# Two-layer trunk: gated convolution, memory attention, and top-k sparse attention

A Trainium2 kernel in Tile, and a series of changes to it. Each change is traced through the code, then its result is given.

The kernel keeps the transposed activations in SBUF as a high and a low F32R part (`xhi`, `xlo`) and forms each projection from three matmul products accumulated in PSUM; `split_w` loads and splits the weights. Layer A computes gated units, a 31-tap causal convolution on the scalar and vector engines at low priority, memory attention and gates, and stores intermediates in DRAM before `out_group` and a layer norm. Layer B computes indexer scores, finds a per-row top-256 threshold by bisection on float bits, then runs memory attention, masked attention, the output projection and a layer norm. Pools are opened and closed as a stack on two sides of SBUF, and the tiles of one tag rotate through `bufs` slots. The framework derives all semaphore waits from the tile accesses, and a slot passes on after every access to its previous tile.

## The inputs

The reference program's inputs, by name, type and shape:

~~~text
x: float32 [1, 1024, 1024]
mem: float32 [1, 256, 1024]
mem_ln_g: float32 [1024]
mem_ln_b: float32 [1024]
a_w_in: float32 [1, 1024, 5632]
a_conv_w: float32 [1, 31, 1536]
a_conv_b: float32 [1, 1536]
a_ln_g: float32 [1, 1536]
a_ln_b: float32 [1, 1536]
a_w_mkv: float32 [1, 1024, 1024]
a_w_out: float32 [1, 2048, 1024]
a_post_g: float32 [1, 1024]
a_post_b: float32 [1, 1024]
b_w_in: float32 [1, 1024, 4936]
b_w_mkv: float32 [1, 1024, 1024]
b_w_out: float32 [1, 2048, 1024]
b_post_g: float32 [1, 1024]
b_post_b: float32 [1, 1024]
~~~

## The kernel

This version passes the check below.

~~~python
import math
from contextlib import ExitStack
import concourse.bass as bass
import concourse.tile as tile
from concourse import mybir
from concourse.masks import make_identity
from concourse._compat import with_exitstack
F32 = mybir.dt.float32
F32R = mybir.dt.float32r
I32 = mybir.dt.int32
BF16 = mybir.dt.bfloat16
AF = mybir.ActivationFunctionType
OP = mybir.AluOpType
AX = mybir.AxisListType
PSUM = bass.MemoryType.PSUM
P = 128
T = 1024
D = 1024
KD = D // P
NMEM = 256
CONV_CH = 1536
NCONV = CONV_CH // P
TAPS = 31
MEM_HEADS = 4
ATT_HEADS = 12
IDX_HEADS = 8
IDX_DIM = 64
TOPK = 256
NB = T // P
ALPHA = 4 ** 0.25
LN_EPS = 1e-5
SCALE = P ** -0.5
BIG = 3.0e33
NEG = -1e30
A_QM = 3072
A_GATE = 3584
B_K = 1536
B_V = 1664
B_QI = 1792
B_KI = 2304
B_QM = 2376
B_GATE = 2888
SLOPES = [2.0 ** -(i + 1) for i in range(8)] + [2.0 ** -((2 * i + 1) / 2) for i in range(4)]
@with_exitstack
def trunk(ctx, tc, x, mem, mem_g, mem_b, a_w_in, conv_w, conv_b, ln_g, ln_b,
          a_w_mkv, a_w_out, a_pg, a_pb, b_w_in, b_w_mkv, b_w_out, b_pg, b_pb, out, dbg=None):
    nc = tc.nc
    dbg = dbg or {}
    def pool(name, side="left", **kw):
        return tc.tile_pool(name=name, bufs=1, side=side, reuse_waits="tile", **kw)
    const = ctx.enter_context(tc.tile_pool(name="const", bufs=1))
    xt = ctx.enter_context(tc.tile_pool(name="xt", bufs=1))
    wp = ctx.enter_context(tc.tile_pool(name="wp", bufs=1))
    small = ctx.enter_context(tc.tile_pool(name="small", bufs=4))
    ps = ctx.enter_context(tc.tile_pool(name="ps", bufs=1, space=PSUM))
    def low(n):
        return tc.high_priority(offset=-n)
    ident = const.tile([P, P], F32, name="ident")
    make_identity(nc, ident)
    ones = const.tile([P, P], F32, name="ones")
    nc.gpsimd.memset(ones, 1.0)
    eps = const.tile([P, 1], F32, name="eps")
    nc.gpsimd.memset(eps, LN_EPS)
    NR = TAPS + 5
    chan = const.tile([P, NCONV, NR], F32, name="chan")
    xhi = xt.tile([P, KD, T], F32R, name="xhi")
    xlo = xt.tile([P, KD, T], F32R, name="xlo")
    cnt = [0]
    def uid():
        cnt[0] += 1
        return cnt[0]
    def psum():
        return ps.tile([P, 512], F32, tag="pj", bufs=2, name=f"pj{uid()}")
    def psum_t():
        return ps.tile([P, 512], F32, tag="pt", bufs=2, name=f"pt{uid()}")
    def split_w(src3, shape):
        n = uid()
        raw = wp.tile(shape, F32, tag="wraw", bufs=4, name=f"wr{n}")
        nc.sync.dma_start(raw, src3)
        hi = wp.tile(shape, F32R, tag="whi", bufs=6, name=f"wh{n}")
        lo = wp.tile(shape, F32R, tag="wlo", bufs=6, name=f"wl{n}")
        nc.scalar.activation(hi, raw, AF.Copy)
        nc.gpsimd.tensor_tensor(lo, raw, hi.bitcast(F32), op=OP.subtract)
        return hi, lo
    def load_cols(w, c0, n=P):
        res = []
        for g in range(2):
            res.append(split_w(w[g * 512:(g + 1) * 512, c0:c0 + n].rearrange("(k p) c -> p k c", p=P), [P, 4, n]))
        return res
    def project(pieces, mhi, mlo, c0, n, o):
        for k in range(KD):
            hi, lo = pieces[k // 4]
            wh, wl = hi[:, k % 4, :], lo[:, k % 4, :]
            xh, xl = mhi[:, k, c0:c0 + n], mlo[:, k, c0:c0 + n]
            nc.tensor.matmul(o, wh, xh, start=(k == 0), stop=False)
            nc.tensor.matmul(o, wh, xl, start=False, stop=False)
            nc.tensor.matmul(o, wl, xh, start=False, stop=(k == KD - 1))
    def split_ps(hi, lo, src):
        nc.scalar.activation(hi, src, AF.Copy)
        nc.vector.tensor_tensor(lo, src, hi.bitcast(F32), op=OP.subtract)
    def split_sb(hi, lo, src):
        nc.scalar.activation(hi, src, AF.Copy)
        nc.gpsimd.tensor_tensor(lo, src, hi.bitcast(F32), op=OP.subtract)
    def ln_stats(src):
        n = uid()
        st = small.tile([P, 2, 6], F32, tag="bnst", name=f"bnst{n}")
        for i in range(2):
            nc.vector.bn_stats(st[:, i, :], src[:, i * 512:(i + 1) * 512])
        mv = small.tile([P, 2], F32, tag="bnmv", name=f"bnmv{n}")
        nc.vector.bn_aggr(mv, st)
        rs = small.tile([P, 1], F32, tag="bnrs", name=f"bnrs{n}")
        nc.scalar.activation(rs, mv[:, 1:2], AF.Sqrt, bias=eps)
        nc.vector.reciprocal(rs, rs)
        nb = small.tile([P, 1], F32, tag="bnnb", name=f"bnnb{n}")
        nc.vector.tensor_scalar(nb, mv[:, 0:1], rs, -1.0, op0=OP.mult, op1=OP.mult)
        return rs, nb
    def layer_norm(dst, src, g, b):
        rs, nb = ln_stats(src)
        nc.scalar.activation(dst, src, AF.Identity, bias=nb, scale=rs)
        nc.gpsimd.tensor_tensor(dst, dst, g, op=OP.mult)
        nc.vector.tensor_tensor(dst, dst, b, op=OP.add)
    def transpose_in(src, hi, lo, t, f=None):
        for g in range(2):
            o = psum_t()
            for j in range(4):
                k = 4 * g + j
                nc.tensor.transpose(o[:, j * P:(j + 1) * P], src[:, k * P:(k + 1) * P], ident)
            dh, dl = hi[:, 4 * g:4 * g + 4, t * P:(t + 1) * P], lo[:, 4 * g:4 * g + 4, t * P:(t + 1) * P]
            split_ps(dh, dl, o.rearrange("p (a b) -> p a b", a=4))
    def dram(name):
        return tc.dram_tile([P, T], F32, name=name)
    SC = {}
    with ExitStack() as actx:
        convp = actx.enter_context(pool("convp"))
        c_sh = convp.tile([P, T], F32, name="c_sh")
        sumd = convp.tile([P, T], F32, name="sumd")
        sumsq = convp.tile([P, T], F32, name="sumsq")
        def co_tile(name):
            return convp.tile([P, T], F32, tag="co", bufs=4, name=name)
        hctx = ExitStack()
        hp = hctx.enter_context(pool("hp"))
        psb = hctx.enter_context(pool("psb", space=PSUM))
        mctx = ExitStack()
        am = mctx.enter_context(pool("am", side="right"))
        for t in range(NB):
            xn = hp.tile([P, T], F32, tag="h", bufs=4, name=f"xn{t}")
            nc.sync.dma_start(xn, x[t * P:(t + 1) * P, :])
            transpose_in(xn, xhi, xlo, t)
        rows = [am.tile([NR, n], F32, tag="sg", bufs=2, name=f"rows{i}") for i, n in enumerate((T, 512))]
        with tc.high_priority(offset=300):
            nc.gpsimd.memset(rows[1][32:, :], 0.0)
            for i, sl in enumerate((slice(0, T), slice(T, CONV_CH))):
                nc.scalar.dma_start(rows[i][:TAPS, :], conv_w[:, sl])
                for j, v in enumerate((conv_b, ln_g, ln_b)):
                    nc.scalar.dma_start(rows[i][TAPS + j:TAPS + j + 1, :], v[sl].unsqueeze(0))
            for j, v in enumerate((mem_g, mem_b)):
                nc.scalar.dma_start(rows[0][TAPS + 3 + j:TAPS + 4 + j, :], v.unsqueeze(0))
        co = psum()
        cv = co[:, :NCONV * NR].rearrange("p (a b) -> p a b", a=NCONV)
        for i in range(NCONV):
            nc.tensor.transpose(cv[:, i, :], rows[i // 8][:, (i % 8) * P:(i % 8 + 1) * P], ident[:NR, :NR])
        nc.vector.tensor_copy(chan, cv)
        mhi = am.tile([P, KD, NMEM], F32R, name="mhi")
        mlo = am.tile([P, KD, NMEM], F32R, name="mlo")
        def mem_prep():
            mn = []
            for t in range(2):
                mt = am.tile([P, T], F32, tag="sg", bufs=2, name=f"mt{t}")
                nc.sync.dma_start(mt, mem[t * P:(t + 1) * P, :])
                rs, nb = ln_stats(mt)
                nc.scalar.activation(mt, mt, AF.Identity, bias=nb, scale=rs)
                mn.append(mt)
            for g in range(4):
                o = psum()
                ov = o.rearrange("p (a b) -> p a b", a=2)
                mf = am.tile([P, 2, NMEM], F32, tag="mp", bufs=1, name=f"mf{g}")
                for j in range(2):
                    k = 2 * g + j
                    for t in range(2):
                        nc.tensor.transpose(ov[:, j, t * P:(t + 1) * P], mn[t][:, k * P:(k + 1) * P], ident)
                    nc.vector.tensor_scalar(mf[:, j, :], ov[:, j, :], chan[:, k, TAPS + 3:TAPS + 4],
                                            chan[:, k, TAPS + 4:TAPS + 5], op0=OP.mult, op1=OP.add)
                split_sb(mhi[:, 2 * g:2 * g + 2, :], mlo[:, 2 * g:2 * g + 2, :], mf)
        def mem_kv(w, h, kv=None, raw=None):
            pc = load_cols(w, h * P)
            o = psum()
            project(pc, mhi, mlo, 0, NMEM, o[:, :NMEM])
            if raw is None:
                split_ps(kv[:, 0:256], kv[:, 512:768], o[:, :NMEM])
            else:
                nc.scalar.activation(raw[:, 0:256], o[:, :NMEM], AF.Copy)
            pc = load_cols(w, 512 + h * P)
            o = psum()
            project(pc, mhi, mlo, 0, NMEM, o[:, :NMEM])
            vt = am.tile([P, NMEM], F32, tag="vt", bufs=1, name=f"vt{uid()}")
            nc.scalar.activation(vt, o[:, :NMEM], AF.Copy)
            o = psum()
            for j in range(2):
                nc.tensor.transpose(o[:, j * P:(j + 1) * P], vt[:, j * P:(j + 1) * P], ident)
            if raw is None:
                split_ps(kv[:, 256:512], kv[:, 768:1024], o[:, :NMEM])
            else:
                nc.scalar.activation(raw[:, 256:512], o[:, :NMEM], AF.Copy)
        def silu_gate(pl, w, c0, dst):
            pc = load_cols(w, c0)
            for hf in range(2):
                o = psum()
                project(pc, xhi, xlo, hf * 512, 512, o)
                nc.scalar.activation(dst[:, hf * 512:(hf + 1) * 512], o, AF.Silu)
        def mem_attn(pl, w_in, qcol, gcol, h, kv, y):
            n = uid()
            sg = pl.tile([P, T], F32, tag="sg", bufs=2, name=f"msg{n}")
            silu_gate(pl, w_in, gcol + CONV_CH + h * P, sg)
            pc = load_cols(w_in, qcol + h * P)
            qh = pl.tile([P, T], F32R, tag="mqh", bufs=1, name=f"mqh{n}")
            ql = pl.tile([P, T], F32R, tag="mql", bufs=1, name=f"mql{n}")
            for hf in range(2):
                o = psum()
                project(pc, xhi, xlo, hf * 512, 512, o)
                split_ps(qh[:, hf * 512:(hf + 1) * 512], ql[:, hf * 512:(hf + 1) * 512], o)
            kh, vh, kl, vl = (kv[:, i * 256:(i + 1) * 256] for i in range(4))
            for hf in range(2):
                pn = pl.tile([P, 4, NMEM], F32, tag="mp", bufs=1, name=f"mp{n}_{hf}")
                mx = small.tile([P, 4], F32, tag="mx", name=f"mx{n}_{hf}")
                sm = small.tile([P, 4], F32, tag="sm", name=f"sm{n}_{hf}")
                for jj in range(2):
                    o = psum_t()
                    ov = o.rearrange("p (a b) -> p a b", a=2)
                    for j in range(2):
                        b = hf * 4 + jj * 2 + j
                        qs = slice(b * P, (b + 1) * P)
                        nc.tensor.matmul(ov[:, j, :], qh[:, qs], kh, start=True, stop=False)
                        nc.tensor.matmul(ov[:, j, :], qh[:, qs], kl, start=False, stop=False)
                        nc.tensor.matmul(ov[:, j, :], ql[:, qs], kh, start=False, stop=True)
                    ms = mx[:, jj * 2:jj * 2 + 2]
                    nc.vector.tensor_reduce(ms, ov, axis=AX.X, op=OP.max)
                    nc.vector.tensor_scalar(ms, ms, -SCALE, None, op0=OP.mult)
                    for j in range(2):
                        i = jj * 2 + j
                        nc.scalar.activation(pn[:, i, :], ov[:, j, :], AF.Exp, bias=mx[:, i:i + 1], scale=SCALE,
                                             accum_out=sm[:, i:i + 1])
                nc.vector.reciprocal(sm, sm)
                for i in range(4):
                    nc.gpsimd.tensor_scalar(pn[:, i, :], pn[:, i, :], sm[:, i:i + 1], 1.0, op0=OP.mult, op1=OP.mult)
                ph = pl.tile([P, 2, 512], F32R, tag="mph", bufs=1, name=f"mph{n}_{hf}")
                plo = pl.tile([P, 2, 512], F32R, tag="mpl", bufs=1, name=f"mpl{n}_{hf}")
                for k in range(2):
                    o = psum_t()
                    for i in range(4):
                        nc.tensor.transpose(o[:, i * P:(i + 1) * P], pn[:, i, k * P:(k + 1) * P], ident)
                    split_ps(ph[:, k, :], plo[:, k, :], o)
                o = psum_t()
                for k in range(2):
                    vs = slice(k * P, (k + 1) * P)
                    nc.tensor.matmul(o, vh[:, vs], ph[:, k, :], start=(k == 0), stop=False)
                    nc.tensor.matmul(o, vh[:, vs], plo[:, k, :], start=False, stop=False)
                    nc.tensor.matmul(o, vl[:, vs], ph[:, k, :], start=False, stop=(k == 1))
                hs = slice(hf * 512, (hf + 1) * 512)
                nc.vector.tensor_tensor(y[:, hs], o, sg[:, hs], op=OP.mult)
        def u_pair(i):
            h = hp.tile([P, T], F32, tag="h", bufs=4, name=f"h{i}")
            pg = load_cols(a_w_in, CONV_CH + i * P)
            pa = load_cols(a_w_in, i * P)
            for hf in range(2):
                og = psum()
                project(pg, xhi, xlo, hf * 512, 512, og)
                sig = hp.tile([P, 512], F32, tag="sig", bufs=2, name=f"sig{i}_{hf}")
                nc.scalar.activation(sig, og, AF.Sigmoid)
                oa = psum()
                project(pa, xhi, xlo, hf * 512, 512, oa)
                nc.vector.tensor_tensor(h[:, hf * 512:(hf + 1) * 512], oa, sig, op=OP.mult)
            return h
        conv_out = [None] * NCONV
        d_dram = [None] * NCONV
        def conv_pair(hs, i0):
            accs = []
            for i, h in zip((i0, i0 + 1), hs):
                acc = psb.tile([P, T], F32, tag="acc", bufs=2, name=f"acc{i}")
                nc.scalar.activation(acc, h, AF.Identity, bias=chan[:, i, TAPS:TAPS + 1], scale=chan[:, i, TAPS - 1:TAPS])
                accs.append(acc)
            for s in range(TAPS - 1, 0, -1):
                for i, h, acc in zip((i0, i0 + 1), hs, accs):
                    w = chan[:, i, TAPS - 1 - s:TAPS - s]
                    if s > 1:
                        dst = acc
                    else:
                        conv_out[i] = dst = co_tile(f"co{i}")
                        nc.scalar.activation(dst[:, 0:1], acc[:, 0:1], AF.Copy)
                    nc.vector.scalar_tensor_tensor(dst[:, s:], h[:, :T - s], w, acc[:, s:], op0=OP.mult, op1=OP.add)
            for i in (i0, i0 + 1):
                conv_stat(i)
        def conv_stat(i):
            d = conv_out[i]
            if i == 0:
                for hf in range(2):
                    o = psum()
                    nc.tensor.matmul(o, ones, d[:, hf * 512:(hf + 1) * 512], start=True, stop=True)
                    nc.scalar.activation(c_sh[:, hf * 512:(hf + 1) * 512], o, AF.Copy, scale=1.0 / P)
            nc.gpsimd.tensor_tensor(d, d, c_sh, op=OP.subtract)
            if i == 0:
                nc.scalar.activation(sumd, d, AF.Copy)
                nc.scalar.activation(sumsq, d, AF.Square)
            else:
                sq = hp.tile([P, T], F32, tag="sq", bufs=1, name=f"sq{i}")
                nc.scalar.activation(sq, d, AF.Square)
                nc.gpsimd.tensor_tensor(sumd, sumd, d, op=OP.add)
                nc.gpsimd.tensor_tensor(sumsq, sumsq, sq, op=OP.add)
            if i < NCONV - 4:
                d_dram[i] = dram(f"d_dram{i}")
                nc.sync.dma_start(d_dram[i], d)
        ymem_dram = [dram(f"yma{h}") for h in range(MEM_HEADS)]
        gate_dram = [dram(f"ga{i}") for i in range(NCONV)]
        kvb_dram = [dram(f"kvb{h}") for h in range(MEM_HEADS)]
        def head_a(h):
            kv = am.tile([P, T], F32R, tag="kv", bufs=1, name=f"kva{h}")
            mem_kv(a_w_mkv, h, kv=kv)
            y = am.tile([P, T], F32, tag="y", bufs=1, name=f"ya{h}")
            mem_attn(am, a_w_in, A_QM, A_GATE, h, kv, y)
            nc.sync.dma_start(ymem_dram[h], y)
        def kv_b(h):
            kr = am.tile([P, 512], F32, tag="mp", bufs=1, name=f"kvr{h}")
            mem_kv(b_w_mkv, h, raw=kr)
            nc.sync.dma_start(kvb_dram[h][:, :512], kr)
        def gate_a(i):
            sg = am.tile([P, T], F32, tag="sg", bufs=2, name=f"ga{i}")
            silu_gate(am, a_w_in, A_GATE + i * P, sg)
            nc.sync.dma_start(gate_dram[i], sg)
        def u_conv(i):
            hs = [u_pair(i), u_pair(i + 1)]
            with low(50000):
                conv_pair(hs, i)
        u_conv(0)
        u_conv(2)
        mem_prep()
        gate_a(0)
        u_conv(4)
        head_a(0)
        u_conv(6)
        head_a(1)
        u_conv(8)
        head_a(2)
        u_conv(10)
        head_a(3)
        for i in range(1, NCONV):
            gate_a(i)
        for h in range(MEM_HEADS):
            kv_b(h)
        mctx.close()
        if "A1" in dbg:
            for i in range(NCONV):
                if d_dram[i] is not None:
                    continue
                nc.sync.dma_start(out[i * 64:i * 64 + 64, :], conv_out[i][:64])
            return
        octx = ExitStack()
        ao = octx.enter_context(pool("ao", side="right"))
        acc = [ao.tile([P, T], F32, name=f"accA{t}") for t in range(NB)]
        def out_group(w_out, k0, yh, yl, acc, t_order, first=None, after=None):
            wts, cur = None, None
            for (hf, t) in t_order:
                if hf != cur:
                    cur = hf
                    wts = [split_w(w_out[(k0 + k) * P:(k0 + k + 1) * P, hf * 512:(hf + 1) * 512], [P, 512])
                           for k in range(4)]
                o = psum()
                tsl = slice(t * P, (t + 1) * P)
                for k in range(4):
                    wh, wl = wts[k]
                    nc.tensor.matmul(o, yh[:, k, tsl], wh, start=(k == 0), stop=False)
                    nc.tensor.matmul(o, yh[:, k, tsl], wl, start=False, stop=False)
                    nc.tensor.matmul(o, yl[:, k, tsl], wh, start=False, stop=(k == 3))
                a = acc[t][:, hf * 512:(hf + 1) * 512]
                if first is not None:
                    xr = first(t, hf)
                    nc.vector.scalar_tensor_tensor(a, xr, ALPHA, o, op0=OP.mult, op1=OP.add)
                else:
                    nc.vector.tensor_tensor(a, o, a, op=OP.add)
                if after is not None:
                    after(t, hf)
        half_major = [(hf, t) for hf in range(2) for t in range(NB)]
        last_order = [(hf, q * 4 + t) for q in range(2) for hf in range(2) for t in range(4)]
        def load_y(pl, src, dh, dl):
            raw = pl.tile([P, T], F32, tag="gt", bufs=2, name=f"yraw{uid()}")
            nc.sync.dma_start(raw, src)
            split_sb(dh, dl, raw)
        for h in range(MEM_HEADS):
            load_y(ao, ymem_dram[h], xhi[:, h, :], xlo[:, h, :])
        def xres(t, hf):
            xr = ao.tile([P, 512], F32, tag="xr", bufs=2, name=f"xr{t}_{hf}")
            nc.sync.dma_start(xr, x[t * P:(t + 1) * P, hf * 512:(hf + 1) * 512])
            return xr
        stp = psum_t()
        for t in range(NB):
            nc.tensor.matmul(stp[:, t:t + 1], sumd[:, t * P:(t + 1) * P], ones[:, 0:1], start=True, stop=True)
            nc.tensor.matmul(stp[:, 8 + t:9 + t], sumsq[:, t * P:(t + 1) * P], ones[:, 0:1], start=True, stop=True)
        stv = small.tile([P, 16], F32, name="stv")
        nc.vector.tensor_scalar(stv, stp[:, :16], 1.0 / CONV_CH, None, op0=OP.mult)
        m2 = small.tile([P, 8], F32, name="m2")
        nc.vector.tensor_tensor(m2, stv[:, 0:8], stv[:, 0:8], op=OP.mult)
        nc.vector.tensor_tensor(stv[:, 8:16], stv[:, 8:16], m2, op=OP.subtract)
        nc.scalar.activation(stv[:, 8:16], stv[:, 8:16], AF.Sqrt, bias=eps)
        nc.vector.reciprocal(stv[:, 8:16], stv[:, 8:16])
        bc = [sumd, sumsq]
        for q in range(2):
            for g in range(2):
                dgt = ao.tile([P, 4, P], F32, tag="xr", bufs=2, name=f"dg{q}_{g}")
                o = psum_t()
                for j in range(4):
                    t = q * 8 + g * 4 + j
                    nc.vector.tensor_scalar(dgt[:, j, :], ident, stv[:, t:t + 1], None, op0=OP.mult)
                nc.tensor.matmul(o, ones, dgt.rearrange("p a b -> p (a b)"), start=True, stop=True)
                nc.scalar.activation(bc[q][:, g * 512:(g + 1) * 512], o, AF.Copy)
        mean_b, rstd_b = bc
        out_group(a_w_out, 12, xhi[:, 0:4, :], xlo[:, 0:4, :], acc, half_major, first=xres)
        def conv_y(i, dh, dl):
            if d_dram[i] is not None:
                d = co_tile(f"dr{i}")
                nc.sync.dma_start(d, d_dram[i])
            else:
                d = conv_out[i]
            gt = ao.tile([P, T], F32, tag="gt", bufs=2, name=f"gt{i}")
            nc.sync.dma_start(gt, gate_dram[i])
            nc.vector.tensor_tensor(d, d, mean_b, op=OP.subtract)
            nc.vector.tensor_tensor(d, d, rstd_b, op=OP.mult)
            nc.scalar.activation(d, d, AF.Silu, bias=chan[:, i, TAPS + 2:TAPS + 3], scale=chan[:, i, TAPS + 1:TAPS + 2])
            nc.vector.tensor_tensor(d, d, gt, op=OP.mult)
            split_sb(dh, dl, d)
        hctx.close()
        yy = octx.enter_context(pool("yy"))
        yhi = yy.tile([P, 4, T], F32R, name="yhi")
        ylo = yy.tile([P, 4, T], F32R, name="ylo")
        groups = [([8, 9, 10, 11], xhi[:, 4:8, :], xlo[:, 4:8, :]), ([0, 1, 2, 3], xhi[:, 0:4, :], xlo[:, 0:4, :]),
                  ([4, 5, 6, 7], yhi, ylo)]
        for ids, yh, yl in groups[:2]:
            for j, i in enumerate(ids):
                conv_y(i, yh[:, j, :], yl[:, j, :])
            out_group(a_w_out, ids[0], yh, yl, acc, half_major)
        ids, yh, yl = groups[2]
        for j, i in enumerate(ids):
            conv_y(i, yh[:, j, :], yl[:, j, :])
        pgt, pbt = co_tile("pgt"), co_tile("pbt")
        nc.sync.dma_start(pgt, a_pg.partition_broadcast(P))
        nc.sync.dma_start(pbt, a_pb.partition_broadcast(P))
        x1_dram = [dram(f"x1_{t}") for t in range(NB)]
        done = [0] * NB
        def finish_a(t, hf):
            done[t] += 1
            if done[t] < 2:
                return
            z = co_tile(f"x1n{t}")
            layer_norm(z, acc[t], pgt, pbt)
            nc.sync.dma_start(x1_dram[t], z)
            transpose_in(z, xhi, xlo, t)
            if "A2" in dbg:
                nc.sync.dma_start(out[t * P:(t + 1) * P, :], z)
        out_group(a_w_out, ids[0], yh, yl, acc, last_order, after=finish_a)
        octx.close()
    if "A2" in dbg:
        return
    with ExitStack() as bctx:
        bs = bctx.enter_context(pool("bs"))
        slots = [bs.tile([P, T], F32, name=f"xs{i}") for i in range(5)]
        where = {2: (0, 0), 4: (0, 384), 3: (1, 0), 0: (1, 512), 1: (1, 640), 5: (2, 0), 6: (3, 0), 7: (4, 0)}
        def nk(b):
            return (b + 1) * P
        def parts(b):
            n = nk(b)
            return [(0, n)] if n <= 512 else [(0, n // 2), (n // 2, n // 2)]
        def xs(b):
            i, c = where[b]
            return slots[i][:, c:c + nk(b)]
        def in_parts(ap, b):
            return ap.rearrange("p (a c) -> p a c", a=len(parts(b)))
        kh = bs.tile([P, T], F32R, name="kh")
        kl = bs.tile([P, T], F32R, name="kl")
        vh = bs.tile([P, NB, P], F32R, name="vh")
        vl = bs.tile([P, NB, P], F32R, name="vl")
        tau = bs.tile([P, 6], F32, name="tau")
        gate_d = [dram(f"gb{i}") for i in range(ATT_HEADS)]
        yb_d = [dram(f"yb{i}") for i in range(ATT_HEADS + MEM_HEADS)]
        psS_ctx = ExitStack()
        psS = psS_ctx.enter_context(pool("psS", space=PSUM))
        def psum_s():
            return psS.tile([P, 2, 512], F32, tag="S", bufs=2, name=f"S{uid()}")
        with ExitStack() as ictx:
            bi = ictx.enter_context(pool("bi"))
            NQ = T - 2 * P
            kf = bi.tile([P, T], F32, name="kf")
            wt = bi.tile([P, T], F32, name="wt")
            khh = bi.tile([P, T], F32R, name="khh")
            kll = bi.tile([P, T], F32R, name="kll")
            win = bi.tile([P, 6, IDX_HEADS], F32, name="win")
            pc = load_cols(b_w_in, B_KI, IDX_DIM + IDX_HEADS)
            for hf in range(2):
                hs = slice(hf * 512, (hf + 1) * 512)
                o = psum()
                project(pc, xhi, xlo, hf * 512, 512, o[:IDX_DIM + IDX_HEADS, :])
                nc.scalar.activation(kf[:IDX_DIM, hs], o[:IDX_DIM, :], AF.Copy)
                nc.scalar.activation(wt[64:72, hs], o[64:72, :], AF.Copy)
                nc.sync.dma_start(kf[64:128, hs], kf[0:64, hs])
                nc.scalar.activation(khh[:, hs], kf[:, hs], AF.Copy)
                nc.vector.tensor_tensor(kll[:, hs], kf[:, hs], khh[:, hs].bitcast(F32), op=OP.subtract)
            qs = []
            for i in range(4):
                pc = load_cols(b_w_in, B_QI + i * P)
                qf = bi.tile([P, NQ], F32, tag="qf", bufs=2, name=f"qf{i}")
                for c, n in ((0, 512), (512, 256)):
                    o = psum()
                    project(pc, xhi, xlo, 2 * P + c, n, o[:, :n])
                    nc.scalar.activation(qf[:, c:c + n], o[:, :n], AF.Copy)
                qw = bi.tile([P, NQ], F32, tag="qw", bufs=1, name=f"qw{i}")
                nc.sync.dma_start(qw[0:64, :], qf[64:128, :])
                nc.sync.dma_start(qw[64:128, :], qf[0:64, :])
                hw = bi.tile([P, NQ], F32R, tag="hw", bufs=1, name=f"hw{i}")
                nc.scalar.activation(hw, qw, AF.Copy)
                for e in range(2):
                    t = bi.tile([P, NQ], F32R, name=f"qs{2 * i + e}")
                    a, z = slice(64 * e, 64 * e + 64), slice(64 - 64 * e, 128 - 64 * e)
                    nc.scalar.activation(t[a, :], qf[a, :], AF.Copy)
                    nc.vector.tensor_tensor(t[z, :], qw[z, :], hw[z, :].bitcast(F32), op=OP.subtract)
                    qs.append((t, a))
            o = psum()
            ov = o[:, :6 * IDX_HEADS].rearrange("p (a b) -> p a b", a=6)
            for b in range(2, NB):
                nc.tensor.transpose(ov[:, b - 2, :], wt[64:72, b * P:(b + 1) * P], ident[64:72, 64:72])
            nc.vector.tensor_copy(win, ov)
            for b in range(2, NB):
                n = nk(b)
                blk = slice((b - 2) * P, (b - 1) * P)
                pt = parts(b)
                for h in range(IDX_HEADS):
                    t, a = qs[h]
                    S = psum_s()
                    for i, (c, m) in enumerate(pt):
                        nc.tensor.matmul(S[:, i, :m], t[:, blk], khh[:, c:c + m], start=True, stop=False)
                        nc.tensor.matmul(S[:, i, :m], t[a, blk], kll[a, c:c + m], start=False, stop=True)
                    r = bi.tile([P, T], F32, tag="relu", bufs=2, name=f"relu{b}_{h}")
                    nc.scalar.activation(in_parts(r[:, :n], b), S[:, :len(pt), :pt[0][1]], AF.Relu)
                    w = win[:, b - 2, h:h + 1]
                    if h == 0:
                        nc.vector.tensor_scalar(xs(b), r[:, :n], w, None, op0=OP.mult)
                    else:
                        nc.vector.scalar_tensor_tensor(xs(b), r[:, :n], w, xs(b), op0=OP.mult, op1=OP.add)
                nc.gpsimd.memset(xs(b)[0:64, n - 64:n], NEG)
            pc = load_cols(b_w_in, B_K)
            for hf in range(2):
                hs = slice(hf * 512, (hf + 1) * 512)
                o = psum()
                project(pc, xhi, xlo, hf * 512, 512, o)
                split_ps(kh[:, hs], kl[:, hs], o)
            pc = load_cols(b_w_in, B_V)
            vt = bi.tile([P, T], F32, name="vt")
            for hf in range(2):
                o = psum()
                project(pc, xhi, xlo, hf * 512, 512, o)
                nc.scalar.activation(vt[:, hf * 512:(hf + 1) * 512], o, AF.Copy)
            for hf in range(2):
                o = psum()
                for j in range(4):
                    k = hf * 4 + j
                    nc.tensor.transpose(o[:, j * P:(j + 1) * P], vt[:, k * P:(k + 1) * P], ident)
                split_ps(vh[:, hf * 4:hf * 4 + 4, :], vl[:, hf * 4:hf * 4 + 4, :], o.rearrange("p (a b) -> p a b", a=4))
        if "B1" in dbg:
            for b in range(2, NB):
                nc.sync.dma_start(out[b * P:(b + 1) * P, :nk(b)], xs(b))
            return
        with ExitStack() as kctx:
            bm = kctx.enter_context(pool("bm"))
            def threshold():
                def stile(name, dt=F32, bufs=1):
                    return bm.tile([P, 6], dt, tag="s" + name, bufs=bufs, name=name + str(uid()))
                def count(th, c):
                    for b in range(2, NB):
                        j = bm.tile([P, T], BF16, tag="junk", bufs=1, name=f"junk{uid()}")
                        nc.vector.tensor_scalar(j[:, :nk(b)], xs(b), th[:, b - 2:b - 1], None, op0=OP.is_ge, op1=OP.add,
                                                accum_out=c[:, b - 2:b - 1])
                m = stile("m", I32)
                nc.vector.memset(m, 0)
                sgn = stile("sgn")
                c = stile("c")
                nc.vector.memset(sgn, 0.0)
                count(sgn, c)
                nc.vector.tensor_scalar(sgn, c, TOPK - 0.5, 2.0, op0=OP.is_ge, op1=OP.mult)
                nc.vector.tensor_scalar(sgn, sgn, -1.0, None, op0=OP.add)
                for bit in range(30, -1, -1):
                    cand = stile("cand", I32)
                    nc.vector.tensor_scalar(cand, m, 1 << bit, None, op0=OP.bitwise_or)
                    cf = stile("cf")
                    nc.vector.tensor_tensor(cf, cand.bitcast(F32), sgn, op=OP.mult)
                    c = stile("c")
                    count(cf, c)
                    nc.vector.scalar_tensor_tensor(c, c, -(TOPK - 0.5), sgn, op0=OP.add, op1=OP.mult)
                    kp = stile("kp", I32)
                    nc.vector.tensor_scalar(kp, c, 0.0, None, op0=OP.is_gt)
                    nc.vector.copy_predicated(m, kp, cand)
                mf = m.bitcast(F32)
                up = stile("up")
                nc.vector.scalar_tensor_tensor(up, mf, 0.6 * 2.0 ** -23, mf, op0=OP.mult, op1=OP.add)
                nc.vector.tensor_scalar(up, up, 2.0 ** -126, -1.0, op0=OP.max, op1=OP.mult)
                pos = stile("pos", I32)
                nc.vector.tensor_scalar(pos, sgn, 0.0, None, op0=OP.is_gt)
                nc.vector.tensor_copy(tau, up)
                nc.vector.copy_predicated(tau, pos, mf)
            def select():
                it = bm.tile([P, T], I32, tag="dist", bufs=1, name="iota")
                nc.gpsimd.iota(it, pattern=[[1, T]], base=0, channel_multiplier=-1)
                D0 = bm.tile([P, T], F32, name="D0")
                nc.vector.tensor_copy(D0, it)
                off = bm.tile([P, NB], F32, name="off")
                for b in range(NB):
                    nc.gpsimd.memset(off[:, b:b + 1], -float(P * b))
                for b in range(2):
                    nc.scalar.activation(xs(b), D0[:, :nk(b)], AF.Abs, bias=off[:, b:b + 1])
                for b in range(2, NB):
                    n = nk(b)
                    x = xs(b)
                    th = tau[:, b - 2:b - 1]
                    cg = bm.tile([P, 1], F32, tag="cg", bufs=2, name=f"cg{b}")
                    eq = bm.tile([P, T], F32, tag="eq", bufs=1, name=f"eq{b}")[:, :n]
                    cs = bm.tile([P, T], F32, tag="cs", bufs=1, name=f"cs{b}")[:, :n]
                    dist = bm.tile([P, T], F32, tag="dist", bufs=1, name=f"dist{b}")[:, :n]
                    nc.vector.tensor_scalar(cs, x, th, None, op0=OP.is_gt, op1=OP.add, accum_out=cg)
                    nc.vector.tensor_scalar(cg, cg, -1.0, float(TOPK), op0=OP.mult, op1=OP.add)
                    nc.vector.tensor_scalar(eq, x, th, None, op0=OP.is_equal)
                    nc.vector.tensor_tensor_scan(cs, eq, eq, 0.0, op0=OP.add, op1=OP.max)
                    nc.vector.scalar_tensor_tensor(eq, cs, cg, eq, op0=OP.is_gt, op1=OP.mult)
                    nc.vector.scalar_tensor_tensor(eq, x, th, eq, op0=OP.is_lt, op1=OP.max)
                    nc.scalar.activation(dist, D0[:, :n], AF.Abs, bias=off[:, b:b + 1])
                    nc.vector.scalar_tensor_tensor(x, eq, BIG, dist, op0=OP.mult, op1=OP.add)
                for b in range(NB):
                    nc.gpsimd.memset(xs(b)[0:64, nk(b) - 64:nk(b)], BIG)
            with low(2500):
                threshold()
                select()
            for h in range(MEM_HEADS):
                kr = bm.tile([P, 512], F32, tag="kvr", bufs=1, name=f"kvrb{h}")
                nc.sync.dma_start(kr, kvb_dram[h][:, :512])
                kv = bm.tile([P, T], F32R, tag="kv", bufs=1, name=f"kvB{h}")
                split_sb(kv[:, :512], kv[:, 512:], kr)
                y = bm.tile([P, T], F32, tag="y", bufs=2, name=f"ymb{h}")
                mem_attn(bm, b_w_in, B_QM, B_GATE, h, kv, y)
                nc.sync.dma_start(yb_d[ATT_HEADS + h], y)
            for i in range(ATT_HEADS):
                sg = bm.tile([P, T], F32, tag="sg", bufs=2, name=f"gB{i}")
                silu_gate(bm, b_w_in, B_GATE + i * P, sg)
                nc.sync.dma_start(gate_d[i], sg)
        if "B2" in dbg:
            for b in range(NB):
                nc.sync.dma_start(out[b * P:(b + 1) * P, :nk(b)], xs(b))
            return
        with ExitStack() as tctx:
            ba = tctx.enter_context(pool("ba"))
            for h in range(ATT_HEADS):
                pc = load_cols(b_w_in, h * P)
                qh = ba.tile([P, T], F32R, tag="qh", bufs=2, name=f"qh{h}")
                ql = ba.tile([P, T], F32R, tag="ql", bufs=2, name=f"ql{h}")
                for hf in range(2):
                    o = psum()
                    project(pc, xhi, xlo, hf * 512, 512, o)
                    split_ps(qh[:, hf * 512:(hf + 1) * 512], ql[:, hf * 512:(hf + 1) * 512], o)
                sg = ba.tile([P, T], F32, tag="sg", bufs=1, name=f"sgB{h}")
                nc.sync.dma_start(sg, gate_d[h])
                y = ba.tile([P, T], F32, tag="y", bufs=1, name=f"yB{h}")
                pv = None
                for j in range(4):
                    ptiles = []
                    mx = small.tile([P, 2], F32, tag="mx", name=f"mxB{h}_{j}")
                    sm = small.tile([P, 2], F32, tag="sm", name=f"smB{h}_{j}")
                    for e in range(2):
                        b = 2 * j + e
                        n = nk(b)
                        blk = slice(b * P, (b + 1) * P)
                        pt = parts(b)
                        S = psum_s()
                        for i, (c, m) in enumerate(pt):
                            m = max(m, 256)
                            nc.tensor.matmul(S[:, i, :m], qh[:, blk], kh[:, c:c + m], start=True, stop=False)
                            nc.tensor.matmul(S[:, i, :m], qh[:, blk], kl[:, c:c + m], start=False, stop=False)
                            nc.tensor.matmul(S[:, i, :m], ql[:, blk], kh[:, c:c + m], start=False, stop=True)
                        t = ba.tile([P, T], F32, tag="t", bufs=3, name=f"t{h}_{b}")[:, :n]
                        nc.vector.scalar_tensor_tensor(in_parts(t, b), in_parts(xs(b), b), -SLOPES[h] / SCALE,
                                                       S[:, :len(pt), :pt[0][1]], op0=OP.mult, op1=OP.add)
                        nc.vector.tensor_reduce(mx[:, e:e + 1], t, axis=AX.X, op=OP.max)
                        nc.vector.tensor_scalar(mx[:, e:e + 1], mx[:, e:e + 1], -SCALE, None, op0=OP.mult)
                        nc.scalar.activation(t, t, AF.Exp, bias=mx[:, e:e + 1], scale=SCALE, accum_out=sm[:, e:e + 1])
                        nc.vector.reciprocal(sm[:, e:e + 1], sm[:, e:e + 1])
                        nc.gpsimd.tensor_scalar(t, t, sm[:, e:e + 1], 1.0, op0=OP.mult, op1=OP.mult)
                        ptiles.append(t)
                    ph = ba.tile([P, NB, 256], F32R, tag="ph", bufs=2, name=f"ph{h}_{j}")
                    pl = ba.tile([P, NB, 256], F32R, tag="pl", bufs=2, name=f"pl{h}_{j}")
                    for kp in range(j + 1):
                        o = psum()
                        ov = o.rearrange("p (a b) -> p a b", a=2)
                        for kk in range(2):
                            k = 2 * kp + kk
                            for e in range(2):
                                if k <= 2 * j + e:
                                    nc.tensor.transpose(ov[:, kk, e * P:(e + 1) * P], ptiles[e][:, k * P:(k + 1) * P], ident)
                        if kp < j:
                            split_ps(ph[:, 2 * kp:2 * kp + 2, :], pl[:, 2 * kp:2 * kp + 2, :], ov)
                        else:
                            split_ps(ph[:, 2 * j, :], pl[:, 2 * j, :], ov[:, 0, :])
                            split_ps(ph[:, 2 * j + 1, P:], pl[:, 2 * j + 1, P:], ov[:, 1, P:])
                            nc.gpsimd.memset(ph[:, 2 * j + 1, :P].bitcast(F32), 0.0)
                            nc.gpsimd.memset(pl[:, 2 * j + 1, :P].bitcast(F32), 0.0)
                    if j % 2 == 0:
                        pv = psum()
                    po = pv[:, (j % 2) * 256:(j % 2) * 256 + 256]
                    last = 2 * j + 1
                    for k in range(last + 1):
                        nc.tensor.matmul(po, vh[:, k, :], ph[:, k, :], start=(k == 0), stop=False)
                        nc.tensor.matmul(po, vh[:, k, :], pl[:, k, :], start=False, stop=False)
                        nc.tensor.matmul(po, vl[:, k, :], ph[:, k, :], start=False, stop=(k == last))
                    if j % 2 == 1:
                        hs = slice((j // 2) * 512, (j // 2 + 1) * 512)
                        nc.vector.tensor_tensor(y[:, hs], pv, sg[:, hs], op=OP.mult)
                nc.sync.dma_start(yb_d[h], y)
        psS_ctx.close()
    with ExitStack() as octx:
        bo = octx.enter_context(pool("bo"))
        acc = [bo.tile([P, T], F32, name=f"accB{t}") for t in range(NB)]
        gt, bt = bo.tile([P, T], F32, name="gtB"), bo.tile([P, T], F32, name="btB")
        nc.sync.dma_start(gt, b_pg.partition_broadcast(P))
        nc.sync.dma_start(bt, b_pb.partition_broadcast(P))
        def x1res(t, hf):
            xr = bo.tile([P, 512], F32, tag="xr", bufs=3, name=f"xrB{t}_{hf}")
            nc.sync.dma_start(xr, x1_dram[t][:, hf * 512:(hf + 1) * 512])
            return xr
        doneb = [0] * NB
        def finish_b(t, hf):
            doneb[t] += 1
            if doneb[t] < 2:
                return
            z = bo.tile([P, T], F32, tag="z", bufs=2, name=f"zB{t}")
            layer_norm(z, acc[t], gt, bt)
            nc.sync.dma_start(out[t * P:(t + 1) * P, :], z)
        for gi, k0 in enumerate((12, 0, 4, 8)):
            sl = slice(4 * (gi % 2), 4 * (gi % 2) + 4)
            yh, yl = xhi[:, sl, :], xlo[:, sl, :]
            for j in range(4):
                load_y(bo, yb_d[k0 + j], yh[:, j, :], yl[:, j, :])
            out_group(b_w_out, k0, yh, yl, acc, last_order if gi == 3 else half_major,
                      first=x1res if gi == 0 else None, after=finish_b if gi == 3 else None)
_INS = ["x", "mem", "mem_ln_g", "mem_ln_b", "a_w_in", "a_conv_w", "a_conv_b", "a_ln_g", "a_ln_b", "a_w_mkv", "a_w_out",
        "a_post_g", "a_post_b", "b_w_in", "b_w_mkv", "b_w_out", "b_post_g", "b_post_b"]
_SQUEEZE = {n for n in _INS if n not in ("mem_ln_g", "mem_ln_b")}
def kernel(**inputs):
    import numpy as _np
    import concourse.bacc as _bacc
    import concourse.tile as _tile
    from concourse import mybir as _mybir
    from concourse.bass_utils import run_bass_kernel_spmd as _run
    nc = _bacc.Bacc("TRN2", target_bir_lowering=False, num_devices=1)
    arrays, args = {}, []
    for name in _INS:
        a = _np.ascontiguousarray(inputs[name])
        arrays[f"in_{name}_dram"] = a
        ap = nc.dram_tensor(f"in_{name}_dram", a.shape, _mybir.dt.from_np(a.dtype), kind="ExternalInput").ap()
        args.append(ap[0] if name in _SQUEEZE else ap)
    shape = inputs["x"].shape
    o = nc.dram_tensor("out_0_dram", shape, F32, kind="ExternalOutput").ap()
    with _tile.TileContext(nc) as tc:
        trunk(tc, *args, o[0])
    r = _run(nc, [arrays], core_ids=[0])
    return r.results[0]["out_0_dram"]
~~~

## The check

Each version is built for the chip and then run in the instruction-level simulator with its race detector on. The run must end, and the outputs must be finite and agree with the reference within bounds. A version can fail by a data race (a PSUM bank conflict among them), a semaphore race, a deadlock, NaN or inf, wrong values, a read of memory that it has not written, or a refusal by the build. The simulator fills memory that was never written with NaN and refuses most reads of bytes that still belong to an earlier tile. Tile gives a tile its slot at its first write; tiles of one tag take their slots in the order in which the code first writes them, while other ready work may be reordered; a deadlock over slots is found when the kernel is built.

## Change 1, to the kernel above

~~~diff
--- before.py
+++ after.py
@@ -53,6 +53,7 @@
     wp = ctx.enter_context(tc.tile_pool(name="wp", bufs=1))
     small = ctx.enter_context(tc.tile_pool(name="small", bufs=4))
     ps = ctx.enter_context(tc.tile_pool(name="ps", bufs=1, space=PSUM))
+    KVB_AT = (4, 6, 8, 11)
     def low(n):
         return tc.high_priority(offset=-n)
     ident = const.tile([P, P], F32, name="ident")
@@ -75,7 +76,7 @@
         return ps.tile([P, 512], F32, tag="pt", bufs=2, name=f"pt{uid()}")
     def split_w(src3, shape):
         n = uid()
-        raw = wp.tile(shape, F32, tag="wraw", bufs=4, name=f"wr{n}")
+        raw = wp.tile(shape, F32, tag="wraw", bufs=3, name=f"wr{n}")
         nc.sync.dma_start(raw, src3)
         hi = wp.tile(shape, F32R, tag="whi", bufs=6, name=f"wh{n}")
         lo = wp.tile(shape, F32R, tag="wlo", bufs=6, name=f"wl{n}")
@@ -132,13 +133,13 @@
     SC = {}
     with ExitStack() as actx:
         convp = actx.enter_context(pool("convp"))
-        c_sh = convp.tile([P, T], F32, name="c_sh")
         sumd = convp.tile([P, T], F32, name="sumd")
         sumsq = convp.tile([P, T], F32, name="sumsq")
         def co_tile(name):
             return convp.tile([P, T], F32, tag="co", bufs=4, name=name)
         hctx = ExitStack()
         hp = hctx.enter_context(pool("hp"))
+        c_sh = hp.tile([P, T], F32, name="c_sh")
         psb = hctx.enter_context(pool("psb", space=PSUM))
         mctx = ExitStack()
         am = mctx.enter_context(pool("am", side="right"))
@@ -192,7 +193,7 @@
             pc = load_cols(w, 512 + h * P)
             o = psum()
             project(pc, mhi, mlo, 0, NMEM, o[:, :NMEM])
-            vt = am.tile([P, NMEM], F32, tag="vt", bufs=1, name=f"vt{uid()}")
+            vt = am.tile([P, NMEM], F32, tag="y", bufs=1, name=f"vt{uid()}")
             nc.scalar.activation(vt, o[:, :NMEM], AF.Copy)
             o = psum()
             for j in range(2):
@@ -292,10 +293,11 @@
         def conv_stat(i):
             d = conv_out[i]
             if i == 0:
+                o = psb.tile([P, T], F32, tag="acc", bufs=2, name="cmean")
                 for hf in range(2):
-                    o = psum()
-                    nc.tensor.matmul(o, ones, d[:, hf * 512:(hf + 1) * 512], start=True, stop=True)
-                    nc.scalar.activation(c_sh[:, hf * 512:(hf + 1) * 512], o, AF.Copy, scale=1.0 / P)
+                    hs = slice(hf * 512, (hf + 1) * 512)
+                    nc.tensor.matmul(o[:, hs], ones, d[:, hs], start=True, stop=True)
+                    nc.scalar.activation(c_sh[:, hs], o[:, hs], AF.Copy, scale=1.0 / P)
             nc.gpsimd.tensor_tensor(d, d, c_sh, op=OP.subtract)
             if i == 0:
                 nc.scalar.activation(sumd, d, AF.Copy)
@@ -343,8 +345,12 @@
         head_a(3)
         for i in range(1, NCONV):
             gate_a(i)
-        for h in range(MEM_HEADS):
-            kv_b(h)
+            if i in KVB_AT:
+                kv_b(KVB_AT.index(i))
+        hctx.close()
+        yy = actx.enter_context(pool("yy"))
+        yhi = yy.tile([P, 4, T], F32R, name="yhi")
+        ylo = yy.tile([P, 4, T], F32R, name="ylo")
         mctx.close()
         if "A1" in dbg:
             for i in range(NCONV):
@@ -384,7 +390,7 @@
             nc.sync.dma_start(raw, src)
             split_sb(dh, dl, raw)
         for h in range(MEM_HEADS):
-            load_y(ao, ymem_dram[h], xhi[:, h, :], xlo[:, h, :])
+            load_y(ao, ymem_dram[h], yhi[:, h, :], ylo[:, h, :])
         def xres(t, hf):
             xr = ao.tile([P, 512], F32, tag="xr", bufs=2, name=f"xr{t}_{hf}")
             nc.sync.dma_start(xr, x[t * P:(t + 1) * P, hf * 512:(hf + 1) * 512])
@@ -411,7 +417,7 @@
                 nc.tensor.matmul(o, ones, dgt.rearrange("p a b -> p (a b)"), start=True, stop=True)
                 nc.scalar.activation(bc[q][:, g * 512:(g + 1) * 512], o, AF.Copy)
         mean_b, rstd_b = bc
-        out_group(a_w_out, 12, xhi[:, 0:4, :], xlo[:, 0:4, :], acc, half_major, first=xres)
+        out_group(a_w_out, 12, yhi, ylo, acc, half_major, first=xres)
         def conv_y(i, dh, dl):
             if d_dram[i] is not None:
                 d = co_tile(f"dr{i}")
@@ -425,10 +431,6 @@
             nc.scalar.activation(d, d, AF.Silu, bias=chan[:, i, TAPS + 2:TAPS + 3], scale=chan[:, i, TAPS + 1:TAPS + 2])
             nc.vector.tensor_tensor(d, d, gt, op=OP.mult)
             split_sb(dh, dl, d)
-        hctx.close()
-        yy = octx.enter_context(pool("yy"))
-        yhi = yy.tile([P, 4, T], F32R, name="yhi")
-        ylo = yy.tile([P, 4, T], F32R, name="ylo")
         groups = [([8, 9, 10, 11], xhi[:, 4:8, :], xlo[:, 4:8, :]), ([0, 1, 2, 3], xhi[:, 0:4, :], xlo[:, 0:4, :]),
                   ([4, 5, 6, 7], yhi, ylo)]
         for ids, yh, yl in groups[:2]:
~~~

The change moves `c_sh` into `hp`, `vt` to tag `y`, the mean to a `psb` tile `cmean`, cuts `wraw` to three buffers, spreads `kv_b` among the gates, and opens `yy` earlier for `ymem_dram`. Two things are to be checked: whether every access to `hp` and `psb` tiles precedes reuse of their space after `hctx.close()`, and whether `vt` and `y` can alternate in one slot without deadlock.

`c_sh` is accessed only in `conv_stat`, whose last call is traced inside `u_conv(10)`, ahead of `head_a(3)` and the gate loop. `xn`, `h`, `sig`, `sq`, `acc` and `cmean` have no later access either; `conv_y` reads `convp`, `ao` and DRAM tiles. Low priority can delay those accesses, yet the first writes of `yhi` and `ylo`, and later those of the `psS` tiles, wait until every accessor of the tiles in their bytes is done, and no convolution step needs `yy` or `psS`. With `am` still open, left pools of about 122 KiB, 32 for `yy` and 52 for `am` make 206, inside the roughly 208 KiB that the Trainium skill's page "SBUF — State Buffer" gives as usable.

`vt` is written by one activation and last read by two transposes in `mem_kv`. `y` is first written at the end of the first `hf` pass of `mem_attn`'s main loop and last read by the DMA to `ymem_dram[h]`. The single slot goes `vt`, `y` through four heads, then `vt` in the four `kv_b` calls at gates 4, 6, 8 and 11. Each holder's last access precedes the next first write in the code and needs nothing later, so no circle forms. `cmean` needs `conv_out[0]`, by which time the last reads of `acc0` are done and its slot comes free, and each `raw` is read only inside its own `split_w` call.

Verdict: it passes the check.

Result: the version passed the check.

## Change 2, on top of change 1

~~~diff
--- before.py
+++ after.py
@@ -293,11 +293,10 @@
         def conv_stat(i):
             d = conv_out[i]
             if i == 0:
-                o = psb.tile([P, T], F32, tag="acc", bufs=2, name="cmean")
                 for hf in range(2):
-                    hs = slice(hf * 512, (hf + 1) * 512)
-                    nc.tensor.matmul(o[:, hs], ones, d[:, hs], start=True, stop=True)
-                    nc.scalar.activation(c_sh[:, hs], o[:, hs], AF.Copy, scale=1.0 / P)
+                    o = psum()
+                    nc.tensor.matmul(o, ones, d[:, hf * 512:(hf + 1) * 512], start=True, stop=True)
+                    nc.scalar.activation(c_sh[:, hf * 512:(hf + 1) * 512], o, AF.Copy, scale=1.0 / P)
             nc.gpsimd.tensor_tensor(d, d, c_sh, op=OP.subtract)
             if i == 0:
                 nc.scalar.activation(sumd, d, AF.Copy)
~~~

The change computes the mean for `c_sh` in two `psum()` tiles of tag `pj`, one per half, instead of in the `psb` tile `cmean` of tag `acc`. Two things are to be checked: whether the `pj` slots can be handed on in code order when `conv_stat(0)` runs at low priority, and whether each half of `c_sh` is written from its own completed matmul before the subtraction reads it.

Tag `pj` has two slots, first written in code order: `co`, the projections of `u_pair(0)` and `u_pair(1)`, then the two mean tiles, then the projections of `u_conv(2)`. Low priority cannot let a later projection overtake the mean tiles; it only makes that projection wait. The mean matmuls need `conv_out[0]`, which needs `h0`, `chan`, an `acc` slot and a free `co` slot, all produced by earlier code. Each earlier `pj` tile is last read by an instruction already traced, such as the sigmoid or the multiply into `h`. Nothing the mean waits for sits behind it in the tag, so the slots are handed on.

Each half has its own `o` of 512 fp32, one full bank, written by a single matmul with `start=True, stop=True`. The following activation reads that `o` and writes its half of `c_sh`, so it waits for that matmul's completion. `nc.gpsimd.tensor_tensor(d, d, c_sh, op=OP.subtract)` reads all 1024 columns and therefore waits for both activations. It also overwrites `d` in place, after both matmuls have read it.

Verdict: it passes the check.

Result: the version passed the check.

## Change 3, to the kernel above

~~~diff
--- before.py
+++ after.py
@@ -292,10 +292,11 @@
         def conv_stat(i):
             d = conv_out[i]
             if i == 0:
+                o = psb.tile([P, T], F32, tag="acc", bufs=2, name="cmean")
                 for hf in range(2):
-                    o = psum()
-                    nc.tensor.matmul(o, ones, d[:, hf * 512:(hf + 1) * 512], start=True, stop=True)
-                    nc.scalar.activation(c_sh[:, hf * 512:(hf + 1) * 512], o, AF.Copy, scale=1.0 / P)
+                    hs = slice(hf * 512, (hf + 1) * 512)
+                    nc.tensor.matmul(o[:, hs], ones, d[:, hs], start=True, stop=True)
+                    nc.scalar.activation(c_sh[:, hs], o[:, hs], AF.Copy, scale=1.0 / P)
             nc.gpsimd.tensor_tensor(d, d, c_sh, op=OP.subtract)
             if i == 0:
                 nc.scalar.activation(sumd, d, AF.Copy)
~~~

The change computes the mean for `c_sh` in one `psb` tile `cmean` of tag `acc`, half by half, instead of in two `psum()` tiles. Two things are to be checked: whether `cmean` can obtain an `acc` slot in its turn among the `acc` tiles of the convolution pairs, and whether each matmul into `o[:, hs]` stays within one PSUM bank.

Tag `acc` has two slots, and the code writes its tiles in the order `acc0`, `acc1`, `cmean`, `acc2`, `acc3` and onward. The last reads of `acc0` and `acc1` are the one-column copy and the `s == 1` vector step, both in `conv_pair` ahead of its `conv_stat` loop. When `cmean` is first written, its matmul already needs `conv_out[0]`, the product of those last reads of `acc0`, so a slot comes free without help from later code. `cmean` is last read by the second activation into `c_sh`; `acc2` and `acc3` then take the slots in turn. No more than two `acc` tiles are needed at once.

`cmean` is 1024 fp32, or 4 KiB per partition, which is two banks. `hs` selects columns 0 to 511 or 512 to 1023, bytes 0 to 2047 or 2048 to 4095, so each matmul fills exactly one bank. The Trainium skill's page "PSUM — Partial Sum Buffer" limits a matmul output to one bank and confines the clearing of written-bits to it, so the second `start=True` leaves the first half alone.

Verdict: it passes the check.

Result: the version passed the check.

## Change 4, on top of change 1

~~~diff
--- before.py
+++ after.py
@@ -193,7 +193,7 @@
             pc = load_cols(w, 512 + h * P)
             o = psum()
             project(pc, mhi, mlo, 0, NMEM, o[:, :NMEM])
-            vt = am.tile([P, NMEM], F32, tag="y", bufs=1, name=f"vt{uid()}")
+            vt = am.tile([P, NMEM], F32, tag="vt", bufs=1, name=f"vt{uid()}")
             nc.scalar.activation(vt, o[:, :NMEM], AF.Copy)
             o = psum()
             for j in range(2):
~~~

The change gives `vt` in `mem_kv` its own tag `vt` with one buffer in `am`, where it had shared the tag `y`. Two things are to be checked: whether `am` with the added slot fits in SBUF beside every left-side pool alive with it, `yy` included, and whether successive `vt` tiles can pass through their single buffer with every transpose read done before the next write.

`am` holds `sg` 8 KiB, `mhi` and `mlo` 16, `mp`, `kv`, `y`, `mqh`, `mql`, `mph` and `mpl` 4 each, and now `vt` with 256 fp32, 1 KiB: 53 KiB. On the left stand `const` and `small` with about 4 together, `xt` 64, `wp` 30 and `convp` 24, about 122 KiB. While `hp` is open its 28 bring the total to 203. After `hctx.close()`, `yy` takes 32 before `mctx.close()`, so the peak is 122 + 32 + 53 = 207 KiB, within the roughly 208 KiB usable per partition.

Each `mem_kv` call writes `vt` with one activation and reads it with two transposes into a `pj` tile. The transposes stand in the same call, ahead of the next call's activation, over four `head_a` and four `kv_b` calls. They need only `vt`, `ident` and a `pj` slot whose earlier holders are read by earlier code, so `vt` is always released. The next activation waits for that release, which depends on both transposes, so no read meets new bytes. Tag `y` now carries only the `y` tiles, each stored to `ymem_dram[h]` before the next one.

Verdict: it passes the check.

Result: the version passed the check.

## Change 5, to the kernel above

~~~diff
--- before.py
+++ after.py
@@ -75,7 +75,7 @@
         return ps.tile([P, 512], F32, tag="pt", bufs=2, name=f"pt{uid()}")
     def split_w(src3, shape):
         n = uid()
-        raw = wp.tile(shape, F32, tag="wraw", bufs=4, name=f"wr{n}")
+        raw = wp.tile(shape, F32, tag="wraw", bufs=3, name=f"wr{n}")
         nc.sync.dma_start(raw, src3)
         hi = wp.tile(shape, F32R, tag="whi", bufs=6, name=f"wh{n}")
         lo = wp.tile(shape, F32R, tag="wlo", bufs=6, name=f"wl{n}")
~~~

The change lowers the buffer count of tag `wraw` in `split_w` from four to three. Two things are to be checked: whether each `raw` tile is released after its `hi` and `lo` are made, so that `out_group`'s four consecutive `split_w` calls can proceed, and whether a DMA into a reused `wraw` slot waits for both the scalar and the gpsimd reads of the earlier tile.

Each `raw` is written by `nc.sync.dma_start(raw, src3)` and read by two instructions in the same `split_w` call: the scalar copy into `hi` and the gpsimd subtraction into `lo`. No later line touches it, so its life ends before the next call in code order. Releasing it needs one `whi` and one `wlo` slot, of which there are six each. `out_group` keeps four `hi`, `lo` pairs live, and `u_pair` also keeps four through `pg` and `pa`. When a seventh `hi` waits for the first, the matmuls that free the first need only four pairs, whose `raw` tiles come earlier and are already released. Three buffers therefore delay loads but cannot close a circle.

A tile entering a used `wraw` slot waits for the release of the previous holder, and that release depends on all its accessors, the scalar read and the gpsimd read alike. The wait stands on the issuing side before the DMA starts, so no byte is overwritten while either engine still reads. The pool `wp` shrinks from 32 to 30 KiB, so every other pool still fits.

Verdict: it passes the check.

Result: the version passed the check.

## Change 6, to the kernel above

~~~diff
--- before.py
+++ after.py
@@ -139,6 +139,7 @@
             return convp.tile([P, T], F32, tag="co", bufs=4, name=name)
         hctx = ExitStack()
         hp = hctx.enter_context(pool("hp"))
+        c_sh = hp.tile([P, T], F32, name="c_sh")
         psb = hctx.enter_context(pool("psb", space=PSUM))
         mctx = ExitStack()
         am = mctx.enter_context(pool("am", side="right"))
~~~

The change adds a second `c_sh` tile, allocated from `hp`, and rebinds the name to it while the `convp` allocation remains in the code. Two things are to be checked: whether the pools alive together fit in SBUF with `c_sh` in `hp` and the `convp` tile left unwritten, and whether every access to the new `c_sh` comes before its space is reused after `hctx.close()`.

Both `c_sh` lines stay in the code: one `[P, T]` F32 tile in `convp` and one in `hp`, 4 KiB per partition each. A pool reserves, for each tag asked of it, `bufs` times its largest tile. A first write only decides when a tile takes its slot inside that reservation, so the unwritten `convp` tile still costs 4 KiB. On the left, `const` and `small` take about 4 KiB, `xt` 64, `wp` 8 + 12 + 12 = 32, `convp` 4 + 4 + 4 + 16 = 28, and `hp` 16 + 4 + 4 + 4 = 28: about 156 KiB.

`am` on the right needs `sg` 8, `mhi` and `mlo` 16, `vt` 1, and seven 4 KiB tags from `mp` to `mpl`, 53 KiB in all. The sum is about 209 KiB, while the Trainium skill's page "SBUF — State Buffer" leaves about 208 usable, so `am` cannot be placed.

The second place is in order: `c_sh` is accessed only in `conv_stat`, and `u_conv(10)` makes its last call long before `hctx.close()`. The build stops on space alone.

Verdict: the build refuses it.

Result: the version was refused by the build.

~~~text
ValueError: Not enough space for pool "am" with 53 kb per partition, max_allocated=0 in MemoryType.SB. There was 51.875 kb per partition left
  Pool allocated at kernel.py:145
  line 764, in kernel: trunk(tc, *args, o[0])
~~~
